# A change to a kernel

A Trainium2 kernel in raw Bass. Each change is traced through the code before it is run; then its result is given, and at the end why.

## The inputs

From the reference program:

~~~python
D_MODEL = 1024
BATCH = 1
SEQ = 256
DEPTH = 1
GRID_W = 64
D_MIX = D_MODEL
HEAD_DIM = 64
N_Q_HEADS = 8
N_KV_HEADS = 2
GQA_GROUP = N_Q_HEADS // N_KV_HEADS
ATTN_W = N_Q_HEADS * HEAD_DIM
KV_W = N_KV_HEADS * HEAD_DIM
LRU_W = D_MIX - ATTN_W
LRU_BLOCKS = 8
LRU_BW = LRU_W // LRU_BLOCKS
LRU_C = 8.0
CONV_W = 4
CONV_PAD_L = 2
ROPE_THETA = 10000.0
ROPE_HALF = HEAD_DIM // 2
Q_BLOCK = 128
N_EXPERTS = 32
TOP_K = 4
D_FF = D_MODEL
SWIGLU_ALPHA = 1.702
SWIGLU_LIMIT = 7.0
MOE_BLOCK = 256
NORM_EPS = 1e-5
IN_W = ATTN_W + 2 * KV_W + 2 * LRU_W
DEPTH_2 = 2
MEM_LEN = 256
N_EVEN = (DEPTH_2 + 1) // 2
N_ODD = DEPTH_2 // 2
EPS = 1e-6
A_HEADS = 4
A_WIDTH = D_MODEL // 2
HEAD_DIM_2 = A_WIDTH // A_HEADS
IDX_HEADS = 16
IDX_DIM = 64
TOPK_MAX = 256
ROPE_THETA_2 = 500000.0
POOL_WINDOWS = (2, 4, 8, 16)
B_WIDTH = D_MODEL - A_WIDTH
POOL_GROUP = B_WIDTH // len(POOL_WINDOWS)
AB_SIZES = (A_WIDTH, A_WIDTH, A_WIDTH, B_WIDTH, IDX_HEADS * IDX_DIM, IDX_HEADS, IDX_DIM)
C_HEADS = 4
def setup_inputs(seed=0):
    out = dict(first_inputs(seed))
    for name, value in second_inputs(seed + 1).items():
        if name != "x":
            out[name + "_2"] = value
    return out
def setup_inputs(seed=0):
    import zlib
    import numpy as np
    out = dict(_drawn_inputs(seed))
    spreads = {}
    factors = {'b_gate': 7.039,
     'b_up': 8.0,
     'b_down': 6.932,
     'norm_cross_2': 8.0,
     'norm_mem_2': 5.876,
     'a_q_norm_2': 8.0,
     'a_k_norm_2': 8.0,
     'conv_b_in_2': 5.544,
     'conv_dw_b_2': 3.117,
     'conv_ln_b_2': 6.406,
     'cross_q_norm_2': 8.0,
     'cross_k_norm_2': 8.0}
    for name, (base, spread) in spreads.items():
        noise = np.random.default_rng([zlib.crc32(name.encode()), seed]).standard_normal(out[name].shape)
        drawn = base * np.exp(spread * noise) if base else spread * noise
        out[name] = __import__('jax').numpy.asarray(drawn.astype(out[name].dtype))
    for name, factor in factors.items():
        out[name] = (out[name] * factor).astype(out[name].dtype)
    return out
~~~

## The kernel

This version passes the check below. Parts that the changes do not touch are left out, as marked.

~~~python
from contextlib import ExitStack
import numpy as np
import concourse.bass as bass
from concourse import mybir
F32 = mybir.dt.float32
I32 = mybir.dt.int32
ALU = mybir.AluOpType
ACT = mybir.ActivationFunctionType
AX = mybir.AxisListType.X
P = 128
T = 256
D = 1024
C = D // P
UNIT = 2048
RING = 12
E = 32
NARROW = 64
# ... lines 18 to 20 left out
NG = FF2 // 256
# ... lines 22 to 24 left out
IDX = 64
INDEX_BANKS = (0, 1, 6, 7)
ROUNDS = 64 // 8
FAR = -3.0e38
TAKEN = -3.4e38
# ... lines 30 to 38 stand in the diff
    AT[_name] = N_UNITS
    N_UNITS += _n
HELD = 8
EARLY = AT["w_out"]
assert EARLY % HELD == 0 and RING == 12
# ... lines 44 to 47 left out
def slot_of(u):
    return u % HELD if u < EARLY else (u - EARLY) % RING
def loads_of(u):
    if u < EARLY:
        return u // HELD + 1
    return (u - EARLY) // RING + 1 + (EARLY // HELD if slot_of(u) < HELD else 0)
# ... lines 54 to 75 left out
RES = {1: 0, 3: 1, 4: 2, 5: 3, 6: 4, 7: 5}
STATS = (0, 2, 3, 5, 7, 9, 11, 13)
DEVS = (0, 2, 4, 8, 10, 12, 14, 16)
SCALED = {0: 0, 2: 1, 3: 2, 4: 3, 5: 4, 6: 5, 7: 6}
UNSCALED = {2: 0, 3: 2, 4: 3, 5: 4, 6: 5, 7: 6}
def stat_bank(n):
# ... lines 82 to 89 stand in the diff
    def mark(self, ins):
        ins.then_inc(self.sem, 1)
        self.n += 1
    def settle(self):
        self.eng.wait_ge(self.sem, self.offset + self.n)
    def link(self, ins):
        self.mark(ins)
        self.settle()
def build(nc, x, mem, stream, vecs, tables, moe_b, b_down, w_router, b_router, mem_kv, out):
    with ExitStack() as ctx:
        def sb(name, shape, dt=F32):
            return ctx.enter_context(nc.sbuf_tensor(name, shape, dt))
        def sem(name):
            return ctx.enter_context(nc.semaphore(name))
        ring = sb("ring", [P, RING, UNIT])
        xT = sb("xT", [P, C, T])
        xn = sb("xn", [P, C, T])
        xg = sb("xg", [P, C, T])
        sq = sb("sq", [P, C, T])
# ... lines 109 to 114 left out
        tsq = sb("tsq", [P, 2, 512])
        tv = sb("tv", [P, 2, 512])
        prob = sb("prob", [P, 2, 2, T])
        pT = sb("pT", [P, 2, 2, T])
        std = sb("std", [P, 512])
        rinv = sb("rinv", [P, 512])
# ... lines 121 to 128 left out
        un = sb("un", [P, 2, T])
# ... lines 130 to 135 left out
        PS = [ctx.enter_context(nc.psum_tensor(f"bank{i}", [P, 512], F32)) for i in range(8)]
# ... lines 137 to 140 left out
        def reg(a, *shape, rows=P):
            n = int(np.prod(shape))
            v = B[0:rows, a:a + n]
            if len(shape) == 2:
                return v.rearrange("p (a b) -> p a b", a=shape[0])
            if len(shape) == 3:
                return v.rearrange("p (a b c) -> p a b c", a=shape[0], b=shape[1])
            return v
        def two(bank):
            return PS[bank][:, :].rearrange("p (a t) -> p a t", a=2)
        def over(ap, n):
            return ap.unsqueeze(1).broadcast_to((P, n, ap.shape[-1]))
# ... lines 153 to 165 left out
        def spare(t, a, *shape):
            v = t[:, :, :].rearrange("p a b -> p (a b)")[:, a:a + int(np.prod(shape))]
            return v.rearrange("p (a b) -> p a b", a=shape[0]) if len(shape) == 2 else v
# ... lines 169 to 177 left out
        G = reg(7680, 2, E + 1)
# ... lines 179 to 186 left out
        GT = reg(8192, T)
# ... lines 188 to 198 left out
        dv = reg(4640, 2, 512)
        up = reg(5664, 4, 272)
# ... lines 201 to 213 left out
        co = [reg(10240, 8, T), reg(2048, 8, T)]
        rmem = reg(12304, T)
        def held(i, a):
            return ring[:, HELD + i, :].rearrange("p (a b) -> p a b", a=a)
        memT = held(0, 8)
# ... lines 219 to 226 stand in the diff
        csg = reg(6400, 2, T)
        ON_PE = (7,)
# ... lines 229 to 236 left out
        kept = {8: (reg(0, UNIT),), 9: (reg(UNIT, UNIT),), 7: (reg(2 * UNIT, UNIT),),
                10: (flat4(prob), flat4(pT)), 11: (flat(tsq), flat(tv))}
        kept_count = 16 * sum(len(parts) for parts in kept.values())
        GATE_BANKS = (4, 5, 6, 7, 0, 1, 4, 5)
        hstd = [std[:, :], prob[:, 0, :, :].rearrange("p b t -> p (b t)"), prob[:, 1, 0, :]]
# ... lines 242 to 256 stand in the diff
            f_sig f_h conv_sig hp_ready diag_ready dwc_mm cross_ready hc_pe hc_dve lnsum_mm lnd_ready lnsq_ready
            lnstd_ready lnz_ready lnsig_ready yc_ready out_stored""".split()
        S = {n: sem(n) for n in names}
        moe_sem_names = """sel_ready selg_ready selT_mm selT_ready xa_mm xgt_ready xs_mm xs_ready y_mm y_ready
            y_zero y_half wscat_mm chain chain2
            g_mm g_ready u_mm u_ready tg_mm tu_mm sig_in sig_ready h_ready""".split()
# ... lines 263 to 265 left out
        block = ctx.enter_context(nc.Block())
        @block.sync
        def _(sp):
# ... lines 269 to 272 left out
            sp.dma_start(xT[:], x).then_inc(S["x_loaded"], 16)
            for u in range(HELD):
                if u == 2:
                    sp.dma_start(ring[:, HELD, :], mem).then_inc(S["mem_loaded"], 16)
# ... lines 277 to 401 left out
        def _(pe):
            def tile(u, t, n=P):
                return ring[:, slot_of(u), t * P:t * P + n]
            def await_unit(u):
                pe.wait_ge(landed[slot_of(u)], 16 * loads_of(u))
            def stationary(u, dst, rhs, ready=None, after=None):
                await_unit(u)
                for m in range(2):
                    for k in range(C):
                        if ready is not None and m == 0:
                            pe.wait_ge(ready[0], ready[1] + k // ready[2] + 1)
                        mm = pe.matmul(dst[:, m, :], tile(u, m * C + k), rhs[:, k, :], start=(k == 0),
                                       stop=(k == C - 1))
                        if after is not None and (m, k) in after:
                            after[m, k]()
                mm.then_inc(S["units_done"], 1)
            def gained(n):
                return S["xg_ready"], C * n, 1
            def normed(n):
                return S["xn_ready"], 4 * SCALED[n], 2
            def stat(n):
                pe.wait_ge(S["ssum_ready"], n + 1)
                for b in range(2):
                    for c in range(2):
                        mm = pe.matmul(PS[stat_bank(n)][:, b:b + 1], sq[:, c, b * P:(b + 1) * P], tb("ones")[:, 0:1],
                                       start=(c == 0), stop=(c == 1))
                if n == 2:
                    pe.wait_ge(S["unsum_ready"], 1)
                    for b in range(2):
                        mm = pe.matmul(PS[stat_bank(n)][:, 2 + b:3 + b], un[:, 0, b * P:(b + 1) * P],
                                       tb("ones")[:, 0:1], start=True, stop=True)
                mm.then_inc(S["stat_mm"], 1)
            def spread(n):
                pe.wait_ge(S["std_ready"], DEVS[n] + (4 if n == 2 else 2))
                for bank, src in ((4, nst), (7, nst2)) if n == 2 else ((stat_bank(n), nst),):
                    for b in range(2):
                        mm = pe.matmul(PS[bank][:, b * P:(b + 1) * P], src[:, b:b + 1].broadcast_to((P, P)),
                                       tb("ident"), start=True, stop=True)
                mm.then_inc(S["stat_mm"], 1)
            def first_unit(n, u, dst):
                stationary(u, dst, xg, gained(n), {(0, 7): lambda: stat(n), (1, 4): lambda: spread(n)})
# ... lines 443 to 668 left out
            def tokens_major(g):
# ... lines 670 to 675 left out
                mm.then_inc(S["tok_mm"], 1)
# ... lines 677 to 692 left out
            def gates_major():
                pe.wait_ge(S["lg_ready"], 3)
                for tk in range(2):
# ... lines 696 to 702 stand in the diff
                gates_major()
# ... lines 704 to 710 stand in the diff
                    mm = pe.matmul(bank[:, tk * P:(tk + 1) * P], selg[:, tk, :], tb("ident"), start=True,
                                   stop=True)
# ... lines 713 to 715 left out
            def pick_tokens(n, w):
                pe.wait_ge(M["sel_ready"], n + 1)
                for tk in range(2):
                    for h in range(2):
                        at = 512 * (h ^ w)
# ... lines 721 to 729 left out
            def scatter_halves(n, part):
                if part == 0:
                    pe.wait_ge(M["y_zero"], n + 1)
                for c in ((0, 4, 1, 5), (2, 6, 3, 7))[part]:
                    rows = slice(NARROW * (c // 4), NARROW * (c // 4 + 1))
# ... lines 735 to 739 left out
            def weights(e, j, kk, h):
                if isinstance(e, int) and j in kept:
                    at = D * kk + 512 * h
                    part = UNIT // len(kept[j])
# ... lines 744 to 840 left out
                def down(j, kk, h):
                    f = 2 * (j - 8) + kk
                    mm = pe.matmul(PS[6 + h][:, :], hT[f // 4][:, f % 4, :], weights(e, j, kk, h),
                                   start=(f == 0), stop=(f == C - 1))
                    if frees and kk == h == 0:
                        mm.then_inc(S["units_done"], 1)
                    return mm
# ... lines 848 to 954 left out
            for j in range(4):
# ... lines 956 to 967 left out
                else:
                    for i in range(4):
                        at = 4 * (j - 2) + i
# ... lines 971 to 988 left out
            await_unit(u)
            pe.wait_ge(S["pooled_ready"], 4)
# ... lines 991 to 993 left out
            def score2(a, bank):
                pe.wait_ge(S["dqn_ready"], 4)
# ... lines 996 to 1000 left out
            def output2(a, bank):
                h = a - 8
                for kb in range(2):
# ... lines 1004 to 1014 stand in the diff
            heads(8, 4, score2, output2, pooled_part)
            for j in range(4):
                part_linear(AT["ab_out"] + j, j, mix, (0, 1, 2, 3), False, (S["o_ready"], 9) if j == 0 else None)
            def cross(l):
                cq, c_o = AT[f"cq{l}"], AT[f"co{l}"]
# ... lines 1020 to 1051 left out
                score(first, two(2)).then_inc(S["score_mm"], 1)
                head_sum(4 * l + 2, PS[5])
                score(first + 1, two(3)).then_inc(S["score_mm"], 1)
# ... lines 1055 to 1060 left out
            def head_sum(p, bank):
                pe.wait_ge(S["cqsum_ready"], p + 1)
                for b in range(2):
                    at = T + 2 * (p % 4) + b
                    mm = pe.matmul(bank[:, at:at + 1], tsq[:, p % 2, b * P:(b + 1) * P],
                                   tb("ones")[:, 0:1], start=True, stop=True)
# ... lines 1067 to 1099 stand in the diff
                if j >= 4:
                    pe.wait_ge(S["hp_ready"], j - 3)
                if j == 0:
                    first_unit(5, AT["conv_in"], two(0))
# ... lines 1104 to 1108 left out
            for t in range(TAPS):
                pe.wait_ge(S["diag_ready"], t + 1)
                for h in range(2):
                    mm = pe.matmul(PS[4 + t % 2][halves[(h + t) % 2], 0:T], diag[halves[h], t % NDIAG, :],
                                   hp[halves[h], c, t:t + T], start=(t < 2), stop=(t == TAPS - 2),
                                   skip_group_check=True)
# ... lines 1115 to 1151 left out
                key_scales(1, 0, 4)
                key_scales(1, 1, 7)
# ... lines 1154 to 1160 stand in the diff
                wide_pass(e, e, True)
                pe.br(f"pe_kept{e}_done")
# ... lines 1163 to 1172 left out
        def _(act):
            chain = Chain(act, S["act_chain"])
            def f(out_, in_, fn, **kw):
                return act.activation(out_, in_, fn, **kw)
            def squares(n, j):
                if n == 0:
                    act.wait_ge(S["x_loaded"], 32)
                elif n == 2:
                    act.wait_ge(S["xmoe_ready"], j + 1)
                else:
                    act.wait_ge(S["res_ready"], 4 * RES[n] + j + 1)
                f(sq[:, 2 * j:2 * j + 2, :], xT[:, 2 * j:2 * j + 2, :], ACT.Square).then_inc(S["sq_ready"], 1)
            def deviation(n, eps):
                if n == 0:
                    act.wait_ge(S["vec_loaded"], 32)
                act.wait_ge(S["stat_mm"], STATS[n] + 1)
                f(nst[:, :], PS[stat_bank(n)][:, 0:2], ACT.Sqrt, scale=1.0 / D, bias=V(eps)).then_inc(S["std_ready"], 1)
            def copy_spread(n):
                act.wait_ge(S["stat_mm"], STATS[n] + 2)
                f(rb[:, :], PS[7 if n == 2 else stat_bank(n)][:, 0:T], ACT.Copy).then_inc(S["rb_ready"], 1)
            def norm(n, eps="eps6"):
                for j in range(4):
                    squares(n, j)
                deviation(n, eps)
                copy_spread(n)
# ... lines 1198 to 1326 left out
            for a in range(8):
# ... lines 1328 to 1335 left out
                if a % 2:
                    act.wait_ge(S["o_mm"], a + 1)
                    f(at1[:, a // 2, :], two(4)[:, 0, :], ACT.Copy).then_inc(S["o_ready"], 2)
            act.wait_ge(S["o_ready"], 8)
            f(sq[:, 0:4, :], at1[:, :, :], ACT.Square).then_inc(S["osq_ready"], 1)
# ... lines 1341 to 1346 left out
            for tk in range(2):
                last = f(exr[:, tk, :], lg[:, tk, 0:E], ACT.Exp, bias=gs[:, tk:tk + 1])
            last.then_inc(S["gex_ready"], 1)
            act.wait_ge(S["std_ready"], DEVS[1] + 2)
            for g in range(4):
                act.wait_ge(S["tok_mm"], g + 1)
                f(xtok[:, g // 2, 512 * (g % 2):512 * (g % 2) + 512], PS[6 + g % 2][:, :], ACT.Identity,
                  scale=nst[:, g // 2:g // 2 + 1])\
# ... lines 1355 to 1362 stand in the diff
                f(xgt, PS[4][:, :], ACT.Copy).then_inc(M["xgt_ready"], 1)
            def copy_xs(n):
                act.wait_ge(M["xs_mm"], nth(n, 0))
                f(xs[:, :, :], PS[5][:, :].rearrange("p (c n) -> p c n", c=4), ACT.Copy).then_inc(M["xs_ready"], 1)
            def widen_xs(n):
# ... lines 1368 to 1373 left out
                f(xw[:, 0:4, NARROW:WIDE], pb[:, :, NARROW:WIDE], ACT.Copy).then_inc(M["xs_ready"], 1)
            def selected(n, bank):
                act.wait_ge(M["selT_mm"], n + 1)
                f(selgT, bank[:, 0:T], ACT.Copy).then_inc(M["selT_ready"], 1)
            def halves(n):
                for kind in range(2):
                    name, dst = (("g", gA), ("u", uA))[kind]
                    act.wait_ge(M[f"{name}_mm"], nth(n, 0))
                    f(dst[0], PS[4 + kind][:, :], ACT.Copy).then_inc(M[f"{name}_ready"], 1)
# ... lines 1383 to 1463 left out
            for j in range(4):
                act.wait_ge(S["units_done"], AT["dk"] + j + 1)
                if j >= 2:
                    act.wait_ge(S["dstat_mm"], j - 1)
                f(tsq[:, j % 2, :], PS[2 + j % 2][:, :], ACT.Square).then_inc(S["dsq_ready"], 1)
                f(dqk[:, 2 * j:2 * j + 2, :], two(2 + j % 2), ACT.Identity, scale=V("ak" if j < 2 else "aq"))\
                    .then_inc(S["dqk_ready"], 1)
                for h in range(4 * j, 4 * j + 4):
                    relu(h)
                if j < 2:
                    act.wait_ge(S["dstat_mm"], j + 1)
                    if j:
                        act.wait_ge(S["dqn_ready"], 1)
                    f(std[:, :], PS[4][:, :], ACT.Sqrt, scale=1.0 / P, bias=V("eps6")).then_inc(S["dstd_ready"], 1)
            act.wait_ge(S["dstat_mm"], 4)
# ... lines 1479 to 1493 stand in the diff
                first = 12 + 4 * l
                def query(j):
                    p = 4 * l + j
                    if j == 0:
                        await_first(cross_norm(l))
# ... lines 1499 to 1505 left out
                    for c in range(2):
                        last = f(cqn[l][:, 2 * j + c, :], src[:, c, :], ACT.Identity,
                                 scale=V(f"cqg{l}", c))
                    last.then_inc(S["cq_raw"], 1)
# ... lines 1510 to 1520 left out
                f(rq[:, 0:6], PS[5][:, T:T + 6], ACT.Sqrt, scale=1.0 / T, bias=V("eps6")).then_inc(S["cqstd_ready"], 1)
                heads(first, 4, rq, lambda a: two(2 + a % 2),
# ... lines 1523 to 1535 stand in the diff
            ffn(0)
            norm(5)
            for h in range(2):
                chain.mark(f(fold[64 * h:64 * (h + 1), :], tb("ident")[64 * h:64 * (h + 1), 64 * h:64 * (h + 1)], ACT.Copy))
            def tap(t):
                f(diag[:, t % NDIAG, :], fold, ACT.Copy, scale=V("dw", ON_PE[0] * TAPS + t))\
                    .then_inc(S["diag_ready"], 1)
            for j in range(8):
                if j == 2:
                    chain.settle()
# ... lines 1546 to 1586 left out
        def _(dve):
# ... lines 1588 to 1590 left out
            def gains(n, j, gain):
                if n == 0:
                    dve.wait_ge(S["x_loaded"], 32)
                elif n == 2:
                    dve.wait_ge(S["xmoe_ready"], j + 1)
                else:
                    dve.wait_ge(S["res_ready"], 4 * RES[n] + j + 1)
                for c in (2 * j, 2 * j + 1):
                    g = gfm[:, c:c + 1] if n == 2 else V(gain, c)
                    ts(xg[:, c, :], xT[:, c, :], g, None, ALU.mult).then_inc(S["xg_ready"], 1)
            def add_squares(n, j):
                dve.wait_ge(S["sq_ready"], 4 * n + j + 1)
                settle()
                if j:
                    o = tt(sq[:, 0:2, :], sq[:, 0:2, :], sq[:, 2 * j:2 * j + 2, :], ALU.add)
                    if j < 3:
                        mark(o)
                    else:
                        o.then_inc(S["ssum_ready"], 1)
# ... lines 1610 to 1622 left out
            def normalize(n):
                dve.wait_ge(S["xg_ready"], C * n + C)
                dve.wait_ge(S["rb_ready"], SCALED[n] + 1)
                for j in range(4):
                    tt(xn[:, 2 * j:2 * j + 2, :], xg[:, 2 * j:2 * j + 2, :], over(rb[:, :], 2), ALU.mult)\
                        .then_inc(S["xn_ready"], 1)
            def scale_first(u, bank, dst, done):
                dve.wait_ge(S["units_done"], u + 1)
                tt(dst, two(bank), over(rb[:, :], 2), ALU.mult).then_inc(done, 1)
# ... lines 1632 to 1639 stand in the diff
                    gains(n, j, gain)
                    add_squares(n, j)
            def heads(first, count, scale, between=None, sparse=False, paired=False):
                def maxima(a):
                    dve.wait_ge(S["score_mm"], a + 1)
# ... lines 1645 to 1649 left out
                    if sparse:
                        src = tv[:, a % 2, :].rearrange("p (b t) -> p b t", b=2)
                        for b in range(2):
                            at = 2 * (a % 4) + b
# ... lines 1654 to 1658 left out
                    if scale is rq:
                        at = 2 * (a % 4)
# ... lines 1661 to 1873 left out
                def spread(v):
                    return v.unsqueeze(3).broadcast_to((P, 4, 1, WIDE) if wide else (P, 4, 2, NARROW))
                gb, ub = (PS[4 + w], PS[5 - w]) if wide else (PS[6], PS[7])
                g_, u_, s_ = ge[w], ue[w], (sg, gA[0])[w]
                def gate():
                    dve.wait_ge(M["tg_mm"], nth(n, w))
                    step.link(tt(cast(g_), cast(gb[:, :]), spread(bias[0]), ALU.add))
                    ts(g_, g_, 7.0, None, ALU.min).then_inc(M["sig_in"], 1)
# ... lines 1882 to 1988 left out
            def add_index(h):
                dve.wait_ge(S["relu_ready"], h + 1)
                for b in range(2):
# ... lines 1992 to 1994 left out
                    else:
                        if b == 0:
                            dve.wait_ge(S["relu_used"], h)
                        last = stt(to, src, iw[:, b, h:h + 1], to, ALU.mult, ALU.add)
                last.then_inc(S["relu_used"], 1)
            def turn_pair(j):
                pair = dqk[:, 2 * j:2 * j + 2, :]
# ... lines 2002 to 2011 left out
                last = tt(pair[low], straight, drot[j][low], ALU.add)
                if j < 2:
                    link(last)
                    last = tt(pair, pair, rinv[:, :].rearrange("p (a t) -> p a t", a=2), ALU.mult)
                last.then_inc(S["dqn_ready"], 1)
            for j in range(4):
                for h in range(4 * j, 4 * j + 4):
                    add_index(h)
                if j:
                    dve.wait_ge(S["dqn_ready"], j)
# ... lines 2022 to 2030 left out
            for rnd in range(ROUNDS):
                for b in range(2):
                    mark(dve.max(m8b[:, b, :], sc[:, b, 0:(b + 1) * P]))
                settle()
                for b in range(2):
# ... lines 2036 to 2042 stand in the diff
            link(tt(w2[:, 3:4, 15:272], w1[:, 3:4, 15:272], w1[:, 3:4, 7:264], ALU.add))
            rc = tb("rcount").rearrange("p (g t) -> p g t", g=4)
            for g in range(4):
                w = w2 if g % 2 else w1
                mark(tt(iqt[:, 0, 16 * g:16 * g + 16], w[:, g, 16:32], rc[:, g, :], ALU.mult))
                link(stt(iqt[:, 1, :], w[:, g, 16:272], 0.5 ** (g + 1), up[:, g, 16:272], ALU.mult, ALU.subtract))
                mark(dve.tensor_copy(w1[:, g, 16:256], iqt[:, 1, 16:256]))
                tt(w1[:, g, 0:16], iqt[:, 0, 16 * g:16 * g + 16], up[:, g, 16:32], ALU.subtract)\
                    .then_inc(S["pooled_ready"], 1)
                dve.wait_ge(S["pooled_ready"], g + 1)
            turn_pair(3)
            dve.wait_ge(S["dstd_ready"], 3)
# ... lines 2055 to 2061 left out
            def cross(l):
# ... lines 2063 to 2075 left out
                        query_scales(6, 8, 2)
                for j in range(3):
# ... lines 2078 to 2103 stand in the diff
            dve.wait_ge(S["pads_ready"], 9)
            def gated(j):
                dve.wait_ge(S["conv_sig"], j + 1)
                stt(hp[:, j, 30:30 + T], two(j % 4)[:, 0, :] if j else un[:, 0, :], V("cin_b", j), csg[:, j % 2, :], ALU.add, ALU.mult)\
# ... lines 2108 to 2111 left out
            last = {}
            for group in ((0, 1), (2, 3), (4, 5, 6)):
                for t in range(TAPS):
                    for c in group:
# ... lines 2116 to 2119 left out
                        else:
                            dve.wait_ge(S["dve_chain"], last[c])
# ... lines 2122 to 2136 left out
            for j in range(4):
                pair = hc[:, 2 * j:2 * j + 2, :]
# ... lines 2139 to 2156 left out
def stationary_units(w):
    n = w.shape[1] // 256
    return w.reshape(C, P, n, 2, P).transpose(2, 1, 3, 0, 4).reshape(n, P, UNIT)
def row_units(w):
    kk = UNIT // w.shape[1]
    n = w.shape[0] // (P * kk)
    return w.reshape(n, kk, P, w.shape[1]).transpose(0, 2, 1, 3).reshape(n, P, UNIT)
def lay_out_stream(a):
# ... lines 2165 to 2173 left out
    for kind, name in enumerate(("lru_wa", "lru_wi")):
# ... lines 2175 to 2200 left out
    put("conv_in", stationary_units(a["conv_w_in_2"][0].reshape(D, 2, C, P).transpose(0, 2, 1, 3)
                                    .reshape(D, 2 * D)))
    put("conv_out", stationary_units(a["conv_w_out_2"][0]))
    for l in range(2):
        put(f"ck{l}", stationary_units(a["cross_wk_2"][l]))
# ... lines 2206 to 2218 stand in the diff
    def put(name, m):
        v[:, VAT[name]:VAT[name] + m.shape[1]] = m
    for name, value in (("norm1", a["norm1_g"][0]), ("norm2", a["norm2_g"][0]), ("final", a["final_g"]),
                        ("mix0", a["norm_mix_2"][0]), ("mix1", a["norm_mix_2"][1]),
# ... lines 2223 to 2287 left out
    gate, up = (a[n][0].reshape(E, 2, 4, P) for n in ("b_gate", "b_up"))
# ... lines 2289 to 2308 left out
~~~

## The check

Each version is built for the chip and then run in the instruction-level simulator with its race detector on. The run must end, and the outputs must be finite and agree with the reference within bounds. A version can fail by a data race, a semaphore race, a deadlock, NaN or inf, wrong values, a read of memory that it has not written, or a refusal by the build. The simulator fills memory that was never written with NaN and refuses most reads of bytes that still belong to an earlier tile.

## Change 1, to the kernel above

~~~diff
--- before.py
+++ after.py
@@ -30,9 +30,9 @@
 PLAN = [("lru_x", 2), ("q", 2), ("lru_w", 1), ("lru_gate", 2), ("kv", 1), ("cv0", 4), ("ck0", 4),
         ("w_out", 4), ("moe", 12 * E),
         ("iqa", 2), ("ikiw", 1), ("iqb", 2), ("dk", 2), ("dq", 2), ("u", 2), ("dv", 2), ("pool", 1), ("ab_out", 4),
-        ("cq0", 4), ("co0", 4), ("ffn0", 3 * NG),
+        ("cq0", 4), ("co0", 4), ("ffn0", 3 * NG + 1),
         ("conv_in", 8), ("ck1", 4), ("cv1", 4), ("conv_out", 4),
-        ("cq1", 4), ("co1", 4), ("ffn1", 3 * NG)]
+        ("cq1", 4), ("co1", 4), ("ffn1", 3 * NG + 1)]
 AT = {}
 N_UNITS = 0
 for _name, _n in PLAN:
@@ -82,8 +82,11 @@
     return 4 if n == 1 else 6
 def cross_norm(l):
     return 3 + 3 * l
-def ffn_gate_unit(g):
-    return 3 * g - 1 if g else 0
+JOBS = 2 * NG - 2
+LINKED = JOBS + 12
+PARTS = (4, 4, 3)
+def halves_of(v):
+    return PARTS[v % 3]
 class Chain:
     def __init__(self, eng, sem, offset=0):
         self.eng, self.sem, self.offset, self.n = eng, sem, offset, 0
@@ -219,8 +222,24 @@
         kst = [held(1, 8), ckn[1]]
         vst = [held(2, 2), cvt[1]]
         memn = held(3, 8)
-        fh = [reg(512 * s, 2, T) for s in range(2)]
-        fs = [reg(1024 + 512 * s, 2, T) for s in range(2)]
+        fh = reg(0, 2 * NG, T)
+        fs = [reg(7680 + 512 * s, 2, T) for s in range(2)]
+        tx = [reg(5632 + 512 * i, 4, P) for i in range(4)]
+        job_sets = [reg(8704, 3, 512), reg(10240, 3, 512), spare(xg, 0, 3, 512), spare(sq, 0, 3, 512)]
+        down_sets = [reg(a, 3, 512) for a in (8704, 10240, 5632, 7168)]
+        copied = [reg(11776 + 256 * s, 2, P) for s in range(2)]
+        outer = [reg(12288 + P * s, P) for s in range(2)]
+        down_part = reg(11776, 5, P)
+        def quarter(t, kn):
+            return t[:, 0:kn * P].rearrange("p (k t) -> p k t", k=kn)
+        th_ = [[quarter(t, kn) for t in ts_] for kn, ts_ in zip(PARTS, (
+            (tsq[:, 0, :], tsq[:, 1, :], tv[:, 0, :]),
+            (tv[:, 1, :], prob[:, 0, :, :].rearrange("p b t -> p (b t)"), prob[:, 1, :, :].rearrange("p b t -> p (b t)")),
+            (pT[:, 0, :, :].rearrange("p b t -> p (b t)"), pT[:, 1, :, :].rearrange("p b t -> p (b t)"), rinv)))]
+        def hidden(p):
+            return fh[:, 8 * p:8 * p + 2 * PARTS[p], :]
+        def weight_set(i):
+            return job_sets[i % 4] if i < JOBS else down_sets[(i - JOBS) % 4]
         hp = reg(0, 8, 286)
         hc = reg(2304, 8, T)
         yc = reg(4352, 8, T)
@@ -242,15 +261,15 @@
         landed = [sem(f"landed{s}") for s in range(RING)]
         names = """x_loaded vec_loaded consts_loaded router_loaded mem_loaded bd_loaded pads_ready units_done
             sq_ready unsum_ready stat_mm std_ready xn_ready res_ready dve_chain act_chain
-            xg_ready ssum_ready rb_ready un_ready down_mm
+            xg_ready ssum_ready rb_ready un_ready wsum_ready tsum_ready quad_mm quad_copied comb_ready
             lam_exp lx_ready xc_ready qraw_ready qsq_ready vk_ready lgate_ready hstat_mm hstd_ready rot_mm
             qn_ready lru_mm lru_ev lgsq_ready m_ready mult_ready lru_ready
             score_mm nmax_ready exp_done probs_ready pT_mm pT_ready o_mm o_ready
             osq_ready ostat_mm ostd_ready mixed_ready cv_mm
             rout_mm lg_ready gex_ready mask_ready cnt_mm flag_ready tok_mm tok_ready
-            gt_mm gt_ready moe_mm xmoe_ready kept_loaded
+            moe_mm xmoe_ready kept_loaded
             iq_ready irot_in iqn_ready iw_ready iscore_mm relu_ready relu_used
-            dqk_ready dsq_ready dstat_mm dstd_ready drot_in dqn_ready dv_ready u_ready pooled_ready pool_mix
+            dqk_ready dsq_ready dstat_mm dstd_ready drot_in dqn_ready uv_ready pooled_ready
             msq_ready mstat_mm mstd_ready memn_ready ck_raw cksq_ready kstd_ready krec_ready kb_mm kn_ready
             cv_ready k_spilled v_spilled kv_back mem_back ksum_mm cq_raw cqsq_ready cqstat_mm cqstd_ready
             cksum_ready cqsum_ready
@@ -696,7 +715,7 @@
                     for r in range(P // E):
                         mm = pe.matmul(PS[7][E * r:E * (r + 1), tk * P:(tk + 1) * P], G[:, tk, 0:E], tb("ident"),
                                        start=True, stop=True)
-                mm.then_inc(S["gt_mm"], 1)
+                mm.then_inc(S["tok_mm"], 1)
             def first_tokens():
                 pe.wait_ge(S["tok_ready"], 4)
                 pick_tokens(0, 0)
@@ -704,7 +723,7 @@
                 preload((4, 5))
                 turn_tokens(0, 0)
                 preload((6, 7))
-                pe.wait_ge(S["gt_ready"], 1)
+                pe.wait_ge(S["tok_ready"], 5)
             def select_T(n, frees, bank):
                 pe.wait_ge(M["selg_ready"], n + 1)
                 for tk in range(2):
@@ -1004,11 +1023,11 @@
                     mm = pe.matmul(bank[:, 0, :], dv[:, kb, h * P:(h + 1) * P], pT[:, a % 2, kb, :],
                                    start=(kb == 0), stop=(kb == 1))
                 return mm
-            pe.wait_ge(S["dv_ready"], 2)
+            pe.wait_ge(S["uv_ready"], 4)
             def pooled_part(a):
                 j = a - 8
                 if j == 0:
-                    pe.wait_ge(S["pool_mix"], 4)
+                    pe.wait_ge(S["uv_ready"], 8)
                 elif j >= 2:
                     pe.wait_ge(S["nmax_ready"], a + 1)
                 part_linear(AT["ab_out"] + j, j, mix, (4, 5, 6, 7), True, None)
@@ -1067,33 +1086,76 @@
                 mm.then_inc(S["cqstat_mm"], 1)
             def ffn(l):
                 first, n = AT[f"ffn{l}"], cross_norm(l) + 1
-                at = [first]
-                for g in range(NG):
-                    for kind in range(2):
-                        bank = 4 + 2 * (g % 2) + kind
-                        if g >= 2:
-                            pe.wait_ge(S["f_h"], NG * l + g - 1)
-                        if g == kind == 0:
-                            first_unit(n, at[0], two(bank))
-                        else:
-                            stationary(at[0], two(bank), xn, normed(n) if g == 0 else None)
-                        at[0] += 1
-                    if g:
-                        down(l, g - 1, at)
-                down(l, NG - 1, at)
-            def down(l, g, at):
-                u = at[0]
-                at[0] += 1
-                await_unit(u)
-                pe.wait_ge(S["f_h"], NG * l + g + 1)
-                for m in range(C):
-                    for kk in range(2):
-                        mm = pe.matmul(PS[m // 2][:, (m % 2) * T:(m % 2 + 1) * T], tile(u, kk * C + m),
-                                       fh[g % 2][:, kk, :], start=(g == 0 and kk == 0 and m % 2 == 0),
-                                       stop=(g == NG - 1 and kk == 1), skip_group_check=True)
-                    if g == NG - 1 and m % 2 and m < C - 1:
-                        mm.then_inc(S["down_mm"], 1)
-                mm.then_inc(S["units_done"], 1)
+                def products(i, u, kn, x, sums, regions, names, opens=False, closes=False):
+                    ws = weight_set(i)
+                    old = {(k, t): x[:, kn * k:kn * (k + 1), P * t:P * (t + 1)] for k in range(2) for t in range(2)}
+                    weights_ = {"A11": 0, "A12": kn, "D": C, "A22": C + kn}
+                    use = {1: ("A11", old[0, 0]), 2: ("A12", old[1, 0]), 3: (2, old[1, 1]), 4: ("A22", sums[3]),
+                           5: (0, sums[0]), 6: (1, sums[1]), 7: ("D", sums[2])}
+                    for p in names:
+                        a, b = use[p]
+                        for k in range(kn):
+                            lhs = ws[:, a, k * P:(k + 1) * P] if isinstance(a, int) else tile(u, weights_[a] + k)
+                            mm = pe.matmul(regions[p], lhs, b[:, k, :], start=opens and p == names[0] and k == 0,
+                                           stop=closes and p == names[-1] and k == kn - 1, skip_group_check=True)
+                    return mm
+                def piece(bank, r):
+                    return PS[bank][:, r * P:(r + 1) * P]
+                stationary(first, two(4), xg, gained(n), {(0, 7): lambda: stat(n), (1, 4): lambda: spread(n)})
+                stationary(first + 1, two(5), xn, normed(n))
+                def job_bank(i):
+                    return 4 + (i + 2) % 4
+                def job_regions(i):
+                    return {p: piece(job_bank(i), r) for p, r in ((1, 0), (2, 0), (5, 1), (3, 1), (7, 2), (4, 2), (6, 3))}
+                def job_first(i):
+                    if i >= 2:
+                        pe.wait_ge(S["f_h"], NG * l + i // 2)
+                    else:
+                        pe.wait_ge(S["tsum_ready"], 4 * l + 1)
+                    pe.wait_ge(S["wsum_ready"], LINKED * l + i + 1)
+                    products(i, first + 2 + i, 4, xn, tx, job_regions(i), (1, 5, 7, 6), opens=True)\
+                        .then_inc(S["quad_mm"], 1)
+                def job_rest(i):
+                    pe.wait_ge(S["comb_ready"], JOBS * l + i + 1)
+                    products(i, first + 2 + i, 4, xn, tx, job_regions(i), (2, 3, 4), closes=True)\
+                        .then_inc(S["units_done"], 1)
+                def down_regions(j):
+                    x, y = 2 * j, 2 * j + 1
+                    at = {p: piece(x, r) for p, r in ((5, 0), (1, 1), (7, 2), (6, 3))}
+                    at.update({p: piece(y, r) for p, r in ((2, 0), (3, 1), (4, 2))})
+                    return at
+                def down(v, names):
+                    j, p = v // 3, v % 3
+                    b = th_[p]
+                    kn = PARTS[p]
+                    turned = hidden(p)[:, 0:kn, P:T]
+                    return products(JOBS + v, first + 2 * NG + v, kn, hidden(p), (turned, b[0], b[1], b[2]),
+                                    down_regions(j), names, opens=p == 0, closes=p == 2)
+                def down_first(v):
+                    if v < 3:
+                        pe.wait_ge(S["tsum_ready"], 4 * l + 2 + v)
+                    pe.wait_ge(S["wsum_ready"], LINKED * l + JOBS + v + 1)
+                    mm = down(v, (5, 1, 7, 6))
+                    if v % 3 == 2:
+                        mm.then_inc(S["quad_mm"], 1)
+                def down_rest(v):
+                    down(v, (2, 3, 4)).then_inc(S["units_done"], 1)
+                job_first(0)
+                for i in range(1, JOBS):
+                    job_first(i)
+                    job_rest(i - 1)
+                down_first(0)
+                down_first(1)
+                job_rest(JOBS - 1)
+                down_rest(0)
+                down_rest(1)
+                for v in range(2, 9):
+                    down_first(v)
+                    down_rest(v)
+                for v in range(9, 12):
+                    down_first(v)
+                for v in range(9, 12):
+                    down_rest(v)
             cross(0)
             ffn(0)
             for j in range(8):
@@ -1154,7 +1216,7 @@
             output_linear(AT["conv_out"], yc, (S["yc_ready"], 0, 1), spread_keys_again)
             cross(1)
             ffn(1)
-            assert AT["ffn1"] + 3 * NG == N_UNITS
+            assert AT["ffn1"] + 3 * NG + 1 == N_UNITS
             pe.br("pe_done")
             for e, here in kept_from:
                 pe.bass.switch_bb(f"pe_wide{e}", parent=here)
@@ -1355,8 +1417,8 @@
                     .then_inc(S["tok_ready"], 1)
             def first_tokens():
                 copy_picked(0, 0)
-                act.wait_ge(S["gt_mm"], 1)
-                f(GT[:, :], PS[7][:, 0:T], ACT.Copy).then_inc(S["gt_ready"], 1)
+                act.wait_ge(S["tok_mm"], 5)
+                f(GT[:, :], PS[7][:, 0:T], ACT.Copy).then_inc(S["tok_ready"], 1)
                 copy_xs(0)
             def copy_picked(n, w):
                 act.wait_ge(M["xa_mm"], nth(n, w))
@@ -1479,15 +1541,15 @@
             f(rq[:, :], PS[5][:, 0:8], ACT.Sqrt, scale=1.0 / P, bias=V("eps6")).then_inc(S["dstd_ready"], 1)
             for j in range(2):
                 act.wait_ge(S["units_done"], AT["u"] + j + 1)
-                f(up[:, 2 * j:2 * j + 2, 16:272], two(2 + j), ACT.Copy).then_inc(S["u_ready"], 1)
+                f(up[:, 2 * j:2 * j + 2, 16:272], two(2 + j), ACT.Copy).then_inc(S["uv_ready"], 1)
             act.wait_ge(S["units_done"], AT["dv"] + 2)
             for b in range(2):
-                f(dv[:, b, :], PS[6 + b][:, :], ACT.Copy).then_inc(S["dv_ready"], 1)
+                f(dv[:, b, :], PS[6 + b][:, :], ACT.Copy).then_inc(S["uv_ready"], 1)
             act.wait_ge(S["relu_used"], 16)
             act.wait_ge(S["units_done"], AT["pool"] + 1)
             for g in range(4):
                 f(mix[:, 4 + g, :], two(g // 2)[:, g % 2, :], ACT.Identity, scale=V("pool_scale", g))\
-                    .then_inc(S["pool_mix"], 1)
+                    .then_inc(S["uv_ready"], 1)
             heads(8, 4, 1.0, lambda a: tv[:, a % 2, :].rearrange("p (b t) -> p b t", b=2),
                   lambda a, bank: f(mix[:, a - 8, :], bank[:, 0, :], ACT.Copy))
             def cross(l):
@@ -1523,13 +1585,30 @@
                       lambda a, bank: f(co[l][:, 2 * (a - first):2 * (a - first) + 2, :], bank, ACT.Copy),
                       last_query, None, last_deviation)
             def ffn(l):
-                for g in range(NG):
+                def sigmoid(g):
                     if g == 0:
                         await_first(cross_norm(l) + 1)
                     else:
-                        act.wait_ge(S["units_done"], AT[f"ffn{l}"] + ffn_gate_unit(g) + 1)
+                        act.wait_ge(S["units_done"], AT[f"ffn{l}"] + 2 * g + 1)
                     f(fs[g % 2][:, :, :], two(4 + 2 * (g % 2)) if g else un[:, :, :], ACT.Sigmoid)\
                         .then_inc(S["f_sig"], 1)
+                def copy_products(i):
+                    act.wait_ge(S["quad_mm"], (JOBS + 4) * l + i + 1)
+                    if i < JOBS:
+                        dst, bank = copied[i % 2], 4 + (i + 2) % 4
+                    else:
+                        dst, bank = down_part[:, 0:2, :], 2 * (i - JOBS)
+                        if i > JOBS:
+                            act.wait_ge(S["res_ready"], 4 * RES[cross_norm(l) + 1] + 4 + i - JOBS)
+                    f(dst, PS[bank][:, 0:2 * P].rearrange("p (a t) -> p a t", a=2), ACT.Copy)\
+                        .then_inc(S["quad_copied"], 1)
+                sigmoid(0)
+                for i in range(JOBS):
+                    copy_products(i)
+                    if i % 2:
+                        sigmoid((i + 1) // 2)
+                for j in range(4):
+                    copy_products(JOBS + j)
             norm(3)
             cross(0)
             norm(4)
@@ -1632,8 +1711,62 @@
             def norm(n, gain, u, bank):
                 rescale(n)
                 scale_first(u, bank, un[:, :, :], S["un_ready"])
-            def residual(first, n, gain):
+            def weight_sums(l, i):
+                kn = 4 if i < JOBS else halves_of(i - JOBS)
+                u = AT[f"ffn{l}"] + (2 + i if i < JOBS else 2 * NG + i - JOBS)
+                slot = slot_of(u)
+                dve.wait_ge(landed[slot], 16 * loads_of(u))
+                if JOBS <= i < JOBS + 4:
+                    dve.wait_ge(S["units_done"], AT[f"ffn{l}"] + 2 + (JOBS, JOBS, JOBS, JOBS)[i - JOBS] - (2, 1, 0, 0)[i - JOBS])
+                elif i >= 4:
+                    dve.wait_ge(S["units_done"], u - 3)
+                elif i:
+                    dve.wait_ge(S["units_done"], AT[f"ffn{l}"] + 1)
+                def block(t):
+                    return ring[:, slot, t * P:(t + kn) * P]
+                a11, a12, a21, a22 = block(0), block(kn), block(C), block(C + kn)
+                s1, s2, s4 = (weight_set(i)[:, r, 0:kn * P] for r in range(3))
+                mark(tt(s1, a21, a22, ALU.add))
+                link(tt(a21, a21, a11, ALU.subtract))
+                link(tt(s2, s1, a11, ALU.subtract))
+                tt(s4, a12, s2, ALU.subtract).then_inc(S["wsum_ready"], 1)
+            def token_sums(x, kn, t1, t2, t3, t4):
+                b11, b12 = x[:, 0:kn, 0:P], x[:, 0:kn, P:T]
+                b21, b22 = x[:, kn:2 * kn, 0:P], x[:, kn:2 * kn, P:T]
+                mark(tt(t3, b12, b22, ALU.subtract))
+                link(tt(t1, b12, b11, ALU.subtract))
+                link(tt(t2, b22, t1, ALU.subtract))
+                tt(t4, b21, t2, ALU.subtract).then_inc(S["tsum_ready"], 1)
+            def combine(l, i):
+                bank = PS[4 + (i + 2) % 4]
+                dve.wait_ge(S["quad_copied"], (JOBS + 4) * l + i + 1)
+                p1, p5, u_ = copied[i % 2][:, 0, :], copied[i % 2][:, 1, :], outer[i % 2]
+                link(tt(u_, bank[:, 3 * P:4 * P], p1, ALU.add))
+                mid = bank[:, P:3 * P].rearrange("p (a t) -> p a t", a=2)
+                link(tt(mid, mid, over(u_, 2), ALU.add))
+                tt(bank[:, 3 * P:4 * P], bank[:, 2 * P:3 * P], p5, ALU.add).then_inc(S["comb_ready"], 1)
+            def combine_down(l, j):
+                bank = PS[2 * j]
+                dve.wait_ge(S["quad_copied"], (JOBS + 4) * l + JOBS + j + 1)
+                p5, p1, mid, last = down_part[:, 0, :], down_part[:, 1, :], down_part[:, 2:4, :], down_part[:, 4, :]
+                link(tt(last, bank[:, 3 * P:4 * P], p1, ALU.add))
+                pair = bank[:, :].rearrange("p (a r t) -> p a r t", a=2, r=2)[:, :, 0, :]
+                link(tt(mid, pair, over(last, 2), ALU.add))
+                link(tt(last, down_part[:, 3, :], p5, ALU.add))
+                whole = xT[:, 2 * j:2 * j + 2, :].rearrange("p a t -> p (a t)")
+                mark(tt(whole, whole, down_part[:, 1:5, :].rearrange("p a t -> p (a t)"), ALU.add))
+            def finish_down(l, j):
+                dve.wait_ge(S["units_done"], AT[f"ffn{l}"] + 2 * NG + 3 * j + 3)
+                settle()
+                part = xT[:, 2 * j:2 * j + 2, :].rearrange("p a t -> p (a t)")[:, 0:3 * P]
+                tt(part, PS[2 * j + 1][:, 0:3 * P], part, ALU.add).then_inc(S["res_ready"], 1)
+                if l == 0:
+                    gains(5, j, "mix1")
+                    add_squares(5, j)
+            def residual(first, n, gain, between=None):
                 for j in range(4):
+                    if between and j == 2:
+                        between()
                     dve.wait_ge(S["units_done"], first + j + 1)
                     tt(xT[:, 2 * j:2 * j + 2, :], two(j), xT[:, 2 * j:2 * j + 2, :], ALU.add)\
                         .then_inc(S["res_ready"], 1)
@@ -2036,7 +2169,7 @@
                     seen = sc[:, b, 0:(b + 1) * P]
                     mark(dve.match_replace(seen, m8b[:, b, :], seen, TAKEN))
                 settle()
-            dve.wait_ge(S["u_ready"], 2)
+            dve.wait_ge(S["uv_ready"], 2)
             link(tt(w1[:, :, 1:272], up[:, :, 1:272], up[:, :, 0:271], ALU.add))
             link(tt(w2[:, 1:4, 3:272], w1[:, 1:4, 3:272], w1[:, 1:4, 1:270], ALU.add))
             link(tt(w1[:, 2:4, 7:272], w2[:, 2:4, 7:272], w2[:, 2:4, 3:268], ALU.add))
@@ -2078,26 +2211,51 @@
                     add_query(j)
                 query_scales(0, 6, 1)
                 heads(first, 4, rq, last_scale)
-                residual(AT[f"co{l}"], cross_norm(l) + 1, f"ffn{l}")
+                def first_weights():
+                    dve.wait_ge(S["score_mm"], first + 4)
+                    weight_sums(l, 0)
+                residual(AT[f"co{l}"], cross_norm(l) + 1, f"ffn{l}", first_weights)
                 norm(cross_norm(l) + 1, f"ffn{l}", AT[f"ffn{l}"], 4)
             def ffn(l):
-                for g in range(NG):
-                    n = NG * l + g
-                    dve.wait_ge(S["f_sig"], n + 1)
-                    gb, ub = two(4 + 2 * (g % 2)) if g else un[:, :, :], two(5 + 2 * (g % 2))
+                def gate(g):
+                    dve.wait_ge(S["f_sig"], NG * l + g + 1)
+                    gb = two(4 + 2 * (g % 2)) if g else un[:, :, :]
                     link(tt(fs[g % 2][:, :, :], gb, fs[g % 2][:, :, :], ALU.mult))
-                    dve.wait_ge(S["units_done"], AT[f"ffn{l}"] + ffn_gate_unit(g) + 2)
-                    tt(fh[g % 2][:, :, :], ub, fs[g % 2][:, :, :], ALU.mult).then_inc(S["f_h"], 1)
+                def up(g):
+                    dve.wait_ge(S["units_done"], AT[f"ffn{l}"] + 2 * g + 2)
+                    tt(fh[:, 2 * g:2 * g + 2, :], two(5 + 2 * (g % 2)), fs[g % 2][:, :, :], ALU.mult)\
+                        .then_inc(S["f_h"], 1)
+                def hidden_sums(p):
+                    kn = PARTS[p]
+                    dve.wait_ge(S["f_h"], NG * l + (4, 8, NG)[p])
+                    token_sums(hidden(p), kn, hidden(p)[:, 0:kn, P:T], *th_[p])
+                dve.wait_ge(S["xn_ready"], 4 * SCALED[cross_norm(l) + 1] + 4)
+                token_sums(xn, 4, *tx)
+                weight_sums(l, 1)
+                gate(0)
+                up(0)
+                for i in range(JOBS):
+                    combine(l, i)
+                    weight_sums(l, i + 2)
+                    if i % 2:
+                        gate((i + 1) // 2)
+                    elif i:
+                        up(i // 2)
+                        if i in (8, 16):
+                            hidden_sums(i // 8 - 1)
+                up(NG - 1)
+                hidden_sums(2)
+                weight_sums(l, JOBS + 2)
+                weight_sums(l, JOBS + 3)
                 for j in range(4):
+                    combine_down(l, j)
                     if j < 3:
-                        dve.wait_ge(S["down_mm"], 3 * l + j + 1)
-                    else:
-                        dve.wait_ge(S["units_done"], AT[f"ffn{l}"] + 3 * NG)
-                    tt(xT[:, 2 * j:2 * j + 2, :], two(j), xT[:, 2 * j:2 * j + 2, :], ALU.add)\
-                        .then_inc(S["res_ready"], 1)
-                    if l == 0:
-                        gains(5, j, "mix1")
-                        add_squares(5, j)
+                        weight_sums(l, JOBS + 3 * j + 4)
+                    finish_down(l, j)
+                    if j < 3:
+                        weight_sums(l, JOBS + 3 * j + 5)
+                    if j < 2:
+                        weight_sums(l, JOBS + 3 * j + 6)
             cross(0)
             ffn(0)
             norm(5, "mix1", AT["conv_in"], 0)
@@ -2206,13 +2364,14 @@
         put(f"cv{l}", row_units(a["cross_wv_2"][l]))
         put(f"cq{l}", stationary_units(a["cross_wq_2"][l]))
         put(f"co{l}", stationary_units(a["cross_wo_2"][l]))
-        f = s[AT[f"ffn{l}"]:AT[f"ffn{l}"] + 3 * NG]
+        f = s[AT[f"ffn{l}"]:AT[f"ffn{l}"] + 3 * NG + 1]
         g, u = (stationary_units(a[n][l]) for n in ("ffn_w_gate_2", "ffn_w_up_2"))
-        d = row_units(a["ffn_w_down_2"][l])
-        for i in range(NG):
-            f[ffn_gate_unit(i)] = g[i]
-            f[ffn_gate_unit(i) + 1] = u[i]
-            f[min(3 * i + 4, 3 * NG - 1)] = d[i]
+        f[0:2 * NG:2], f[1:2 * NG:2] = g, u
+        for p in range(3):
+            rows = np.zeros((D, D), np.float32)
+            part = a["ffn_w_down_2"][l][D * p:D * (p + 1)]
+            rows[:len(part)] = part
+            f[2 * NG + p::3] = stationary_units(rows)
     return s
 def lay_out_vectors(a):
     v = np.zeros((P, NV), np.float32)
~~~

### Trace

1. Hunks in order.
- PLAN: ffn0 and ffn1 become 3*NG+1 units. PARTS sums to 11, so NG = 11, JOBS = 20, LINKED = 32, and each ffn has 34 units: 22 gate/up and 12 down.
- Buffers: fh at B 0..5632, tx 5632..7680, fs 7680..8704, job_sets at 8704, 10240, xg and sq, down_sets at 8704, 10240, 5632 and 7168, copied/outer/down_part from 11776, th_ in tsq, tv, prob, pT, rinv.
- Semaphores: down_mm, gt_mm, gt_ready, u_ready, dv_ready, pool_mix leave; wsum, tsum, quad_mm, quad_copied, comb_ready, uv_ready arrive (six for six).
- PE: GT uses tok_mm/tok_ready; pooled_part uses uv_ready; ffn becomes seven products per unit, in banks 4..7 for jobs and 0..7 for down.
- ACT: GT and uv counts; ffn has sigmoid and copy_products.
- DVE: weight_sums, token_sums, combine, combine_down, finish_down, the residual hook and a new ffn.
- Host: stream layout for gate, up and down.

2. Merged counts. PE waits `tok_ready` 4 in first_tokens before gates_major, so GT's increment of tok_mm is the fifth; ACT waits for 5 and raises tok_ready to 5, which PE waits for. uv_ready: ACT adds 2 (u), 2 (dv), 4 (pool), all in its own order; waits are 2, 4, 8. These counts agree.

3. Is the algebra right? s1 = A21+A22, D = A21-A11, s2 = s1-A11, s4 = A12-s2; t1 = B12-B11, t2 = B22-t1, t3 = B12-B22, t4 = B21-t2. D and t3 are both negated, so product 7 keeps its sign; product 4 becomes negative, as C21 needs. In the bank: region 0 holds P1, region 1 P5, region 2 P7, region 3 P6. combine makes region 1 = P5+P6+P1, region 2 = P7+P6+P1, region 3 = region 2 + P5. Products 2, 3 and 4 then add into regions 0, 1 and 2, giving C11, C12, C21, C22.

4. PSUM bits. Only the first matmul of products 1,5,7,6 has start=True, which clears the whole bank; the later regions find clear bits and overwrite. The Trainium skill (PSUM) states that VectorE writes leave has_written alone, so products 3 and 4 accumulate on what combine wrote. In combine each instruction has one PSUM input, the other being in SBUF: legal. For down, product 5 opens bank 2j at v%3==0 and product 2 opens bank 2j+1. Both are sound.

5. Job loop by hand, l=0. job_bank: i=0 is 6, 1 is 7, 2 is 4, 3 is 5, matching two(4+2*(g%2)). Job 2 waits f_h 1, given by up(0) before the loop, and wsum 3, from weight_sums(2) after combine(0). At DVE i=2, weight_sums(4) waits until unit first+2 is done; PE ran job_rest(0) after job_first(1). gate(1) at i=1 needs sigmoid(1), which needs units_done first+3 (job 0): met. up(1) at i=2 needs job 1, finished after job_first(2): met. Last: weight_sums(20) at i=18 waits first+20 (job 17), weight_sums(21) at i=19 waits first+21 (job 18). The loop moves.

6. Reuse of buffers. copied[i%2] is rewritten by ACT after quad_mm i+1; PE issued job_first(i) after job_rest(i-2), which waited comb_ready i-1: ordered. fs[g%2]: job 2g-2 waited f_h g-1, hence up(g-2): ordered. xg and sq sets wait for first+1 units, after the first stationary and stat read them. tx is overwritten by down_sets[2] only at first+22. What lies in 8704..10240 during cross is left out; no judgement on first_weights.

7. hidden_sums: at i=8 f_h is 5 (4 needed), at i=16 it is 9 (8 needed), the last needs 11. t1 overwrites B12 in place, and B12 is not among old[0,0], old[1,0], old[1,1] used later. Widths are 512 and 384: they fit.

8. Down phase, first trip, l=0. PE after job_rest(19): down_rest(0), down_rest(1), down_first(2) (wsum 23, given by weight_sums(JOBS+2)), incrementing quad_mm to 21. ACT copies bank 0, quad_copied 21. DVE runs combine_down(0), weight_sums(24), whose wait is units_done first+23, met. Then finish_down(0,0) waits first+25 (down 2 done), met, adds and sets res_ready to 4*2+5 = 13.

9. Next in finish_down, because l == 0: `gains(5, j, "mix1")`, then `add_squares(5, j)`. add_squares begins, for j=0 too, with `dve.wait_ge(S["sq_ready"], 4 * n + j + 1)`, that is 21. Who supplies the 21st? squares(n, j) on ACT gives four per norm; norms 0..4 give 20, so it must be squares(5,0). On ACT the order is `ffn(0)` then `norm(5)`. Inside ffn the tail is `for j in range(4): copy_products(JOBS + j)`. So squares(5,0) stands behind copy_products(21), (22) and (23).

10. Can ACT get through those copies while DVE stands at sq_ready 21? copy_products(21) waits quad_mm 22, which comes from down_first(5). That waits wsum JOBS+6 = 26. DVE has issued weight_sums 0..24, so wsum is 25; index 25 is `weight_sums(l, JOBS + 3 * j + 5)`, placed after `finish_down(l, j)`. PE stops at down_first(5), ACT at quad_mm 22, DVE at sq_ready 21. Even without that edge, copy_products(23) waits res_ready 4*2+4+3 = 15, which finish_down(2) must give. The cycle is closed twice.

11. Could a hidden increment open it? The ACT ffn, squares and norm bodies are printed, and nothing in copy_products touches sq_ready. The old ffn on ACT held only sigmoids before norm(5), so squares(5,0) could follow the first residual; the new copies removed that.

12. Remaining places. down regions: pair picks regions 0 and 2 (P5, P7), the sums land as P1, U4, U3, C22 in xT's order, and finish adds three regions: right. The host layout puts gate on even units, up on odd, down at 2*NG+p step 3: consistent with u.

13. Weighed: the arithmetic and the job pipeline hold as printed. The circular wait among VectorE, ScalarE and TensorE in the first ffn's down phase does not depend on timing, so it is met on every schedule. The forecast is a deadlock in ffn(0), at DVE's wait for sq_ready 21.

Verdict before the run: it deadlocks (chance of passing: 4 in 100).

### Result

The version deadlocked.

~~~text
DeadlockException: Deadlock detected!
simulate(): machine quiescent with 41 timeline(s) still parked — deadlock:
  core 0 I-10877: parked on SemWait { wait: SyncWait { sync_type: semaphore, id: 120, ant_name: Some("sq_ready"), wait_mode: sem_ge_imm, wait_value: Some(21), wait_reg: None }, receive_overhead_ns: 11 }
  core 0 I-12199: parked on SemWait { wait: SyncWait { sync_type: semaphore, id: 119, ant_name: Some("units_done"), wait_mode: sem_ge_reg, wait_value: None, wait_reg: Some("SP_tmp_848") }, receive_overhead_ns: 0 }
  core 0 I-4278: parked on SemWait { wait: SyncWait { sync_type: semaphore, id: 132, ant_name: Some("wsum_ready"), wait_mode: sem_ge_imm, wait_value: Some(26), wait_reg: None }, receive_overhead_ns: 29 }
[cut]
~~~

## Trying a fix

Steps 9 and 10 found this fault. The record at `sq_ready` 21 is VectorE in `add_squares(5, 0)`; the one at `wsum_ready` 26 is TensorE in `down_first(5)`. The repair tried here lets `finish_down` and the weight sums proceed without norm 5's squares. The message is cut.

~~~diff
--- before.py
+++ after.py
@@ -1761,7 +1761,4 @@
                 part = xT[:, 2 * j:2 * j + 2, :].rearrange("p a t -> p (a t)")[:, 0:3 * P]
                 tt(part, PS[2 * j + 1][:, 0:3 * P], part, ALU.add).then_inc(S["res_ready"], 1)
-                if l == 0:
-                    gains(5, j, "mix1")
-                    add_squares(5, j)
             def residual(first, n, gain, between=None):
                 for j in range(4):
@@ -2257,4 +2254,8 @@
                     if j < 2:
                         weight_sums(l, JOBS + 3 * j + 6)
+                if l == 0:
+                    for j in range(4):
+                        gains(5, j, "mix1")
+                        add_squares(5, j)
             cross(0)
             ffn(0)
~~~

With the gains and squares behind the whole down loop, VectorE reaches weight sums 25 to 31 and raises `res_ready` to 16, so ScalarE passes its last copy and enters `norm(5)`. Counts stay unchanged: 32 weight sums, eight `xg_ready` and one `ssum_ready` for norm 5. The main risk is what the deadlock hid: buffers shared with left-out lines of the convolution, or `first_weights` in the second cross block. The printed waits hold for both layers, so a pass is likely. Chance of passing: 79 in 100.

The patched version passed the check.

The run confirms that the ring is gone and that no fault hidden behind it failed the check; the patched version was not run on a chip. The patch cures the fault. It gives up the interleaving of norm 5's gains and sums with `finish_down`. By the printed waits `gains(5, j, "mix1")` could have stayed there, since it waits only for `res_ready`, which `finish_down` has just raised.

## Why change 1 failed

The deciding rule comes from the code: each engine's stream reaches a wait before the lines written behind it. Before the change, ScalarE's `ffn` held only sigmoids, none of which waits for the down phase's additions, so `norm(5)` could follow VectorE's loop trip by trip. A chip would hang too (not run), since the waits are in the program and the Trainium skill's hang page lists unsatisfiable semaphore waits as a cause.

The trace in hindsight. The forecast of a deadlock was right, and steps 9 and 10 decided it. The result also bears out step 5: VectorE passed the job loop, so the waits at first+20 and first+21 were met. The second ring of step 10, through `res_ready` 15, is real in the code. The patched version removes it as well: no `finish_down` waits for norm 5's squares any more, so `finish_down(0, 2)` can raise `res_ready` to 15 before copy 23 needs it. Step 6 left the contents of 8704..10240 during cross open, as those lines are left out; the deadlock did not settle that, and the patched version passed the check with `first_weights` in place in both layers.

To carry over. When a change adds waits to the loops of engines that work together, look for each wait in one engine's loop whose increment another engine gives only after its own loop. That order is safe if the second loop can end without anything that the first engine does behind its wait. It deadlocks if the second loop needs such work, directly or through a third engine.
